# A change to a kernel

A Trainium2 kernel in Tile for eight cores. Each change is traced through the code before it is run; then its result is given, and at the end why.

## The inputs

From the reference program:

~~~python
D_MODEL = 1024
BATCH = 1
SEQ = 512
DEPTH = 2
CHUNK = 64
EPS = 1e-6
ATT_HEAD_DIM = 64
ATT_Q_HEADS = 8
ATT_KV_HEADS = 2
ATT_GROUP = ATT_Q_HEADS // ATT_KV_HEADS
WINDOW = 128
SGU_BLOCK = 128
SGU_GROUPS = 8
SGU_GROUP_DIM = 64
SGU_WIDTH = SGU_GROUPS * SGU_GROUP_DIM
Q_W = ATT_Q_HEADS * ATT_HEAD_DIM
KV_W = ATT_KV_HEADS * ATT_HEAD_DIM
IN_W = Q_W + 2 * KV_W + 2 * SGU_WIDTH
MIX_W = Q_W + SGU_WIDTH
D_FF = 4 * D_MODEL
kernel_name = "hybrid_swa_sink_alibi_gmlp_block"
_drawn_inputs = setup_float32
def setup_float32(seed: int = 0) -> dict:
    key = jax.random.key(0)
    ks = jax.random.split(key, 12)
    f32 = jnp.float32
    x = jax.random.normal(ks[0], (BATCH, SEQ, D_MODEL), f32)
    norm_mix = 1.0 + 0.05 * jax.random.normal(ks[1], (DEPTH, D_MODEL), f32)
    w_in = jax.random.normal(ks[2], (DEPTH, D_MODEL, IN_W), f32) * D_MODEL ** -0.5
    sinks = 0.5 * jax.random.normal(ks[3], (DEPTH, ATT_Q_HEADS), f32)
    w_s = jax.random.normal(ks[4], (DEPTH, SGU_GROUPS, SGU_BLOCK, SGU_BLOCK), f32) * SGU_BLOCK ** -0.5
    b_s = 1.0 + 0.1 * jax.random.normal(ks[5], (DEPTH, SGU_GROUPS, SGU_BLOCK), f32)
    w_o = jax.random.normal(ks[6], (DEPTH, MIX_W, D_MODEL), f32) * MIX_W ** -0.5
    norm_ffn = 1.0 + 0.05 * jax.random.normal(ks[7], (DEPTH, D_MODEL), f32)
    w_up = jax.random.normal(ks[8], (DEPTH, D_MODEL, D_FF), f32) * D_MODEL ** -0.5
    w_down = jax.random.normal(ks[9], (DEPTH, D_FF, D_MODEL), f32) * D_FF ** -0.5
    norm_final = 1.0 + 0.05 * jax.random.normal(ks[10], (D_MODEL,), f32)
    return {"x": x, "norm_mix": norm_mix, "w_in": w_in, "sinks": sinks,
            "w_s": w_s, "b_s": b_s, "w_o": w_o, "norm_ffn": norm_ffn,
            "w_up": w_up, "w_down": w_down, "norm_final": norm_final}
def setup_float32(seed=0):
    import zlib
    import numpy as np
    out = dict(_drawn_inputs(seed))
    spreads = {}
    factors = {'sinks': 6.901}
    for name, (base, spread) in spreads.items():
        noise = np.random.default_rng([zlib.crc32(name.encode()), seed]).standard_normal(out[name].shape)
        drawn = base * np.exp(spread * noise) if base else spread * noise
        out[name] = __import__('jax').numpy.asarray(drawn.astype(out[name].dtype))
    for name, factor in factors.items():
        out[name] = (out[name] * factor).astype(out[name].dtype)
    return out
def setup_inputs():
    return {k: jnp.asarray(v).astype(jnp.bfloat16) for k, v in setup_float32(0).items()}
~~~

## The kernel

This version passes the check below.

~~~python
import numpy as np
import ml_dtypes
import concourse.bass as bass
from concourse import mybir
BF = mybir.dt.bfloat16
F32 = mybir.dt.float32
ALU = mybir.AluOpType
ACTF = mybir.ActivationFunctionType
AX = mybir.AxisListType
C8 = ("core_a", "core_b", "hbm")
NG = 4
F = 72
FS = 65
EPS = 1e-6
GC = 0.7978845608028654
def input_shard_spec():
    return {
        "x": (None, None, C8),
        "norm_mix": (None, C8),
        "norm_ffn": (None, C8),
        "norm_final": (C8,),
        "sinks": (None, C8),
        "w_s": (None, C8, None, None),
        "b_s": (None, C8, None),
        "w_o": (None, None, C8),
        "w_up": (None, None, C8),
        "w_down": (None, C8, None),
    }
def _bias_table():
    q = np.arange(64)[:, None]
    k = np.arange(128)[None, :]
    dist = np.abs(q + 64 - k).astype(np.float32)
    both = np.concatenate([np.concatenate([dist[:, 64:], dist[:, :64]], 1), dist], 0)
    tab = np.zeros((8, 128, 2, 128), np.float32)
    for h in range(8):
        b = -8.0 * (2.0 ** -(h + 1)) * both
        tab[h, :, 0] = b
        first = b.copy()
        first[0:64, 64:128] = -1e31
        tab[h, :, 1] = first
    return tab.reshape(8, 128, 256).astype(ml_dtypes.bfloat16)
class Bank:
    def __init__(self, dt):
        self.dt, self.t, self.idx = dt, None, None
class Op:
    __slots__ = ("fifo", "i", "durs", "fn", "r", "w", "alloc", "free", "g", "bias", "preds", "succs", "prio", "start",
                 "end", "eng", "after", "dma", "inst", "name", "ready")
class Graph:
    def __init__(self):
        self.ops, self.writers = [], {}
    def op(self, name, durs, fn, r=(), w=(), alloc=None, free=(), g=0, after=0.0, dma=0.0, fifo=False):
        o = Op()
        o.fifo = fifo
        durs = DUR.get(name, durs)
        o.i, o.name, o.durs, o.fn, o.r, o.w = len(self.ops), name, durs, fn, list(r), list(w)
        o.alloc, o.free, o.g, o.after, o.dma = alloc, list(free), g, after, dma
        o.inst, o.succs = None, []
        for k in o.w:
            self.writers.setdefault(k, []).append(o)
        self.ops.append(o)
        return o
    def link(self):
        for o in self.ops:
            o.preds = []
            for k in o.r:
                for p in self.writers[k]:
                    if p is not o:
                        o.preds.append(p)
                        p.succs.append(o)
    def schedule(self, stagger, weights):
        for o in reversed(self.ops):
            d = min(o.durs.values()) + (o.dma + 0.9 if o.dma else 0.15)
            o.prio = d + max((s.prio for s in o.succs), default=0.0)
        for o in self.ops:
            o.bias = o.prio - stagger * o.g + weights.get(o.name, 0.0) if o.name not in FIXED else FIXED[o.name]
        free = {"PE": 0.0, "ACT": 0.0, "DVE": 0.0, "POOL": 0.0, "SP": 0.0}
        dma_free, lanes = 0.0, []
        queue = [o for o in self.ops if o.fifo]
        head = {o.i: n for n, o in enumerate(queue)}
        nq = 0
        banks = [0.0] * 8
        missing = {o.i: len(o.preds) for o in self.ops}
        ready, order = [], []
        def arrive(o):
            o.ready = {}
            for e in o.durs:
                t = o.after
                for p in o.preds:
                    hop = 0.02 if p.dma else (0.06 if p.eng == e else (0.2 if p.eng == "PE" else 0.13))
                    t = max(t, p.end + hop)
                o.ready[e] = t
            ready.append(o)
        for o in self.ops:
            if not o.preds:
                arrive(o)
        while ready:
            best = None
            bank_t = min(banks)
            cand = []
            for o in ready:
                e_best = None
                if o.fifo and head[o.i] != nq:
                    continue
                for e, d in o.durs.items():
                    s = max(free[e], o.ready[e])
                    if o.alloc is not None:
                        s = max(s, bank_t)
                    if o.dma and e != "POOL" and len(lanes) >= 8:
                        s = max(s, lanes[-8])
                    if e_best is None or s + d < e_best[0]:
                        e_best = (s + d, s, e)
                cand.append((e_best[1], e_best[2], o))
            lo = min(c[0] for c in cand)
            best = max((c for c in cand if c[0] <= lo + 1e-9), key=lambda c: c[2].bias)
            s, e, o = best
            ready.remove(o)
            o.start, o.eng = s, e
            o.end = s + o.durs[e]
            free[e] = o.end
            if o.alloc is not None:
                b = max((i for i in range(8) if banks[i] <= s + 1e-9), key=lambda i: banks[i])
                o.alloc.idx = b
                banks[b] = 1e9
            for f in o.free:
                banks[f.idx] = o.end + 0.15
            if o.dma:
                ds = max(o.end + (0.45 if e == "POOL" else 0.65), dma_free)
                dma_free = ds + o.dma
                o.end = dma_free + (0.3 if e == "POOL" else 0.95)
                if e != "POOL":
                    lanes.append(o.end)
                if o.fifo:
                    nq += 1
            order.append(o)
            for q in o.succs:
                missing[q.i] -= 1
                if missing[q.i] == 0:
                    arrive(q)
        assert len(order) == len(self.ops)
        order.sort(key=lambda o: (o.start, o.i))
        return max(o.end for o in self.ops), order
DUR = {
    'add': {'DVE': 0.202},
    'bna': {'DVE': 0.075},
    'bns': {'DVE': 0.135},
    'dg': {'DVE': 0.163},
    'dnev': {'ACT': 0.478, 'DVE': 0.6},
    'evA': {'ACT': 0.304, 'DVE': 0.325},
    'evB': {'DVE': 0.258},
    'exp': {'ACT': 0.387},
    'fcp': {'DVE': 0.131, 'ACT': 0.16},
    'gate': {'DVE': 0.196},
    'gel': {'DVE': 0.202},
    'gin': {'DVE': 0.202},
    'hsq': {'ACT': 0.307, 'DVE': 0.202},
    'mev': {'DVE': 0.131, 'ACT': 0.16},
    'npay': {'DVE': 0.196, 'ACT': 0.293},
    'nsq': {'ACT': 0.2, 'DVE': 0.202},
    'osc': {'ACT': 0.198, 'DVE': 0.192},
    'ptev': {'ACT': 0.158, 'DVE': 0.131},
    'qkev': {'ACT': 0.264, 'DVE': 0.198},
    'rbev': {'ACT': 0.158, 'DVE': 0.198},
    'rl': {'DVE': 0.075},
    'rz': {'DVE': 0.335},
    'smax': {'DVE': 0.263},
    'st': {'DVE': 0.077},
    'tanh': {'ACT': 0.2},
    'usq': {'ACT': 0.251},
    'vn': {'DVE': 0.223},
    'vw': {'ACT': 0.147, 'DVE': 0.085, 'POOL': 0.176},
    'wst': {'DVE': 0.25},
    'x0': {'ACT': 0.158, 'DVE': 0.198},
    'trqk': {'PE': 0.14},
    'sc': {'PE': 0.16},
    'trp': {'PE': 0.07},
    'trm': {'PE': 0.07},
    'pv': {'PE': 0.1},
    'nst': {'PE': 0.04},
    'up': {'PE': 1.07},
    'dn': {'PE': 1.07},
    'inA': {'PE': 0.79},
    'inB': {'PE': 0.54},
    'wo': {'PE': 0.54},
    'sum': {'PE': 0.54},
}
FIXED = {"warm": -1e6, "lda": 1e3, "table": 500.0}
STAGGER = 1.0
WEIGHTS = {}
def kernel(tc, ins, outs):
    build(tc, ins, outs)
def build(tc, ins, outs):
    nc = tc.nc
    out = outs[0]
    G = Graph()
    SYNC = mybir.DependencyInfo(mybir.DependencyClass.Sync, mybir.DependencyReason.DATA)
    ET = mybir.EngineType
    import contextlib
    with contextlib.ExitStack() as es:
        kp = es.enter_context(tc.sbuf_pool(name="keep", bufs=1))
        pp = es.enter_context(tc.psum_pool(name="ps", bufs=1))
        def keep(shape, dt, name):
            return kp.tile(shape, dt, name=name, tag=name)
        def lazy(shape, dt, name, tag=None):
            box = []
            def get():
                if not box:
                    box.append(kp.tile(shape, dt, name=name, tag=tag or name))
                return box[0]
            return get
        def engine(o):
            return {"ACT": nc.scalar, "DVE": nc.vector, "POOL": nc.gpsimd, "PE": nc.tensor, "SP": nc.sync}[o.eng]
        XG = {(l, g): keep([128, 8, F], F32, f"xg{l}{g}") for l in range(3) for g in range(NG)}
        XF = {(l, g): keep([128, 8, F], F32, f"xf{l}{g}") for l in range(2) for g in range(NG)}
        MG = {(l, g): keep([128, 8, 128], BF, f"mg{l}{g}") for l in range(2) for g in range(NG)}
        RV = {(l, g): keep([128, 8, 128], BF, f"rv{l}{g}") for l in range(2) for g in range(NG)}
        W_IN = [keep([128, 8, 320], BF, f"win{l}") for l in range(2)]
        W_O = [keep([128, 8, 128], BF, f"wo{l}") for l in range(2)]
        W_UP = [keep([128, 8, 512], BF, f"wup{l}") for l in range(2)]
        W_DN = [keep([128, 4, 1024], BF, f"wdn{l}") for l in range(2)]
        xin = keep([128, NG, 128], BF, "xin")
        gm = keep([128, 2], BF, "gm")
        gf = keep([128, 2], BF, "gf")
        gl = keep([128, 1], BF, "gl")
        bias = keep([128, 2, 128], BF, "bias")
        sink = keep([128, 2], BF, "sink")
        wsl = keep([128, 2, 128], BF, "wsl")
        bsb = keep([128, 2], BF, "bsb")
        ident = keep([128, 128], BF, "ident")
        ones = keep([128, 128], BF, "ones")
        zeroT = keep([64, 64], BF, "zeroT")
        mhalf = keep([128, 1], F32, "mhalf")
        gm32 = keep([128, 2], F32, "gm32")
        gf32 = keep([128, 2], F32, "gf32")
        gl32 = keep([128, 1], F32, "gl32")
        bs32 = keep([128, 2], F32, "bs32")
        sk32 = keep([128, 2], F32, "sk32")
        WST = keep([128, 2, 128], BF, "wst")
        TSC = {(l, g): keep([128, 129], F32, f"tsc{l}{g}") for l in range(2) for g in range(NG)}
        btab = nc.inline_tensor(_bias_table(), name="alibi_bias")
        cc_box, sems, gates = [], [], []
        def PE(name, dur, fn, **kw):
            return G.op(name, {"PE": dur}, lambda o: fn(), **kw)
        def load(name, dma, dst, src, key, after=0.0, eng="SP"):
            def run(o):
                to, frm = dst, src
                if callable(src):
                    to, frm = src()
                    to = dst if to is None else to
                d = engine(o).dma_start(out=to, in_=frm)
                done = [q for q in gates if q.end <= o.start]
                if after > 0 and done:
                    gate = max(done, key=lambda q: q.end)
                    tc.add_manual_dep(d.ins, gate.inst.ins.name, SYNC, reason="load order")
                return d
            return G.op(name, {eng: {"ldp": 1.41, "ldd": 0.46}.get(name, 0.38)}, run, w=[key], after=after, dma=dma, fifo=eng == "SP")
        def send(name, dst, src_fn, key_in, key_out, g, cols=None, a2a=False):
            def run(o):
                cc, s = cc_box[0], sems.pop()
                if a2a:
                    inc = cc.remote_dma_broadcast_einops(dst[:], src_fn()[:], remote_sem=s, rearrange="R p S f -> S p R f")
                else:
                    d = dst[:] if cols is None else dst[:, :, 0:cols]
                    inc = cc.remote_dma_broadcast_einops(d, src_fn()[:], remote_sem=s, repeat="R p f -> S p R f")
                cc.wait_inc(s, inc, acquire=[dst[:]])
            return G.op(name, {"POOL": 0.06}, run, r=key_in, w=[key_out], g=g, dma=0.74)
        def win_segment(l, i, eng):
            pid = get_pid(eng)
            kvh = pid // 4
            src = ins["w_in"][l].rearrange("(k p) n -> p k n", p=128)
            off = (pid * 64, kvh * 64 + 512, kvh * 64 + 640, pid * 64 + 768, pid * 64 + 1280)[i]
            return W_IN[l][:, :, i * 64:(i + 1) * 64], src[:, :, bass.ds(off, 64)]
        def win_key(l, i):
            return ("winA", l) if i < 3 else ("winB", l)
        load("ld", 0.74, xin[:], ins["x"][0].rearrange("(n p) d -> p n d", p=128), "xin")
        pids = {}
        def get_pid(eng):
            if eng not in pids:
                pids[eng] = (nc.scalar if eng == "ACT" else nc.sync).partition_id()
            return pids[eng]
        load("lda", 0.11, gm[:], ins["norm_mix"].rearrange("l d -> d l"), "gm", eng="ACT")
        load("lda", 0.06, sink[:], ins["sinks"].rearrange("l o -> o l").to_broadcast([128, 2]), "sink", eng="ACT")
        G.op("table", {"ACT": 1.28}, lambda o: None, after=0.01)
        for i in range(5):
            load("ldp" if i == 0 else "ldd", 0.73, None, lambda i=i: win_segment(0, i, "SP"), win_key(0, i))
        load("ldd", 0.18, bias[:].rearrange("p a b -> p (a b)"),
             lambda: (None, btab[bass.ds(get_pid("SP"), 1)].rearrange("a p f -> p (a f)")), "bias")
        for name, dma, dst, src in (("wsl", 0.37, wsl, ins["w_s"].rearrange("l o i j -> i (l o) j")),
                                    ("bsb", 0.11, bsb, ins["b_s"].rearrange("l o i -> i (l o)")),
                                    ("gf", 0.11, gf, ins["norm_ffn"].rearrange("l d -> d l"))):
            load("ld", dma, dst[:], src, name, 4.5)
        def load_wo(l, after):
            for half in range(2):
                load("ld", 0.74, W_O[l][half * 64:(half + 1) * 64],
                     ins["w_o"][l][half * 512:(half + 1) * 512, :].rearrange("(k p) n -> p k n", p=64), ("wo", l),
                     after + half * 1.4 if after else 0.0)
        def load_wup(l, after, step=1.4):
            src = ins["w_up"][l].rearrange("(k p) n -> p k n", p=128)
            for i in range(4):
                load("ld", 0.77, W_UP[l][:, i * 2:i * 2 + 2], src[:, i * 2:i * 2 + 2], ("wup", l), after + step * i)
        def load_wdn(l, after, step=1.4):
            src = ins["w_down"][l].rearrange("(k p) n -> p k n", p=128)
            for i in range(4):
                load("ld", 0.77, W_DN[l][:, i], src[:, i], ("wdn", l), after + step * i)
        load_wo(0, 7.0)
        load_wup(0, 9.0, 1.0)
        load_wdn(0, 13.0, 1.2)
        load("ld", 0.06, gl[:], ins["norm_final"].rearrange("(d o) -> d o", o=1), "gl", 17.5)
        t = 18.0
        for i in range(5):
            load("ldp" if i == 0 else "ldd", 0.73, None, lambda i=i: win_segment(1, i, "SP"), win_key(1, i), t)
            t += 1.4
        load_wo(1, t)
        load_wup(1, t + 3)
        load_wdn(1, t + 9)
        def c_ident(o):
            nc.gpsimd.memset(ident[:], 0.0)
            return nc.gpsimd.affine_select(out=ident[:], in_=ident[:], compare_op=ALU.not_equal, fill=1.0, base=0,
                                           pattern=[[-1, 128]], channel_multiplier=1)
        G.op("c", {"POOL": 0.6}, c_ident, w=["ident"])
        def c_const(o):
            nc.vector.memset(ones[:], 1.0)
            nc.vector.memset(zeroT[:], 0.0)
            nc.vector.memset(mhalf[:], -0.5)
            for l in range(2):
                nc.vector.memset(WST[64:128, l, 0:64], 0.0)
        G.op("c", {"DVE": 0.6}, c_const, w=["ones", "zeroT", "mhalf", "wst_z"])
        wb = Bank(F32)
        def warm():
            for i in range(4):
                j = nc.tensor.matmul(wb.t[:, 0:128], lhsT=ones[:], rhs=ones[:], start=True, stop=True)
            return j
        for i in range(14):
            PE("warm", 0.43, warm, r=["ones"], w=["warm"], alloc=wb if i == 0 else None, free=[wb] if i == 13 else [])
        def castop(dst, src, kin, kout, after=0.0):
            G.op("cast", {"DVE": 0.07}, lambda o: nc.vector.tensor_copy(dst, src), r=[kin], w=[kout], after=after)
        castop(gm32[:], gm[:], "gm", "gm32")
        castop(gf32[:], gf[:], "gf", "gf32", 12.0)
        castop(gl32[:], gl[:], "gl", "gl32", 26.0)
        G.op("cast", {"DVE": 0.07}, lambda o: nc.vector.tensor_scalar(
            out=bs32[:], in0=bsb[:], scalar1=0.5, scalar2=None, op0=ALU.mult), r=["bsb"], w=["bs32"], after=11.5)
        def c_sink(o):
            nc.vector.tensor_scalar(out=sk32[:], in0=sink[:], scalar1=-1.0, scalar2=None, op0=ALU.mult)
            for l in range(2):
                for g in range(NG):
                    nc.vector.tensor_copy(TSC[l, g][:, 128:129], sk32[:, l:l + 1])
        G.op("c", {"DVE": 0.8}, c_sink, r=["sink"], w=["sk32"])
        for l in range(2):
            b = Bank(BF)
            PE("tr", 0.1, lambda b=b, l=l: nc.tensor.transpose(b.t[:, 0:128], wsl[:, l, :], ident[:]),
               r=["wsl", "ident"], w=[("wsp", l)], alloc=b, after=10.8)
            def wsc(o, b=b, l=l):
                nc.vector.tensor_scalar(out=WST[0:64, l, :], in0=b.t[0:64, 0:128], scalar1=0.5, scalar2=None, op0=ALU.mult)
                return nc.vector.tensor_scalar(out=WST[64:128, l, 64:128], in0=b.t[64:128, 64:128], scalar1=0.5,
                                               scalar2=None, op0=ALU.mult)
            G.op("wst", {"DVE": 0.3}, wsc, r=[("wsp", l), "wst_z"], w=[("wst", l)], free=[b])
        X = {}
        def pow_op(name, src, src_key, out_key, tag, g):
            r = lazy([128, 1], F32, tag)
            G.op(name, {"POOL": 0.51}, lambda o: nc.gpsimd.tensor_tensor(out=r()[:], in0=src()[:], in1=mhalf[:], op=ALU.pow),
                 r=[src_key, "mhalf"], w=[out_key], g=g)
            return r
        def mean_sq(tag, buf, key, g):
            st = lazy([128, 1], F32, tag)
            G.op("st", {"DVE": 0.08}, lambda o: nc.vector.tensor_reduce(
                out=st()[:], in_=buf[:, :, 64:65].rearrange("p r o -> p (r o)"), axis=AX.X, op=ALU.add),
                r=[key], w=[("st", tag)], g=g)
            return st
        def norm_send(x, xkey, gain, gkey, dst, okey, g, tag, final=False):
            sq = lazy([128, 128], BF, f"sq{tag}", f"sq{g}")
            pay = lazy([128, FS], F32, f"pay{tag}")
            b = Bank(F32)
            G.op("nsq", {"ACT": 0.21}, lambda o: nc.scalar.activation(sq()[:], x()[:], ACTF.Square)
                 if o.eng == "ACT" else nc.vector.tensor_tensor(out=sq()[:], in0=x()[:], in1=x()[:], op=ALU.mult),
                 r=[xkey], w=[("sq", tag)], g=g)
            PE("nst", 0.06, lambda: nc.tensor.matmul(b.t[:, 0:1], lhsT=sq()[:], rhs=ones[:, 0:1], start=True, stop=True),
               r=[("sq", tag), "ones"], w=[("sps", tag)], alloc=b, g=g)
            G.op("nstat", {"DVE": 0.07}, lambda o: nc.vector.tensor_scalar(
                out=pay()[:, 64:65], in0=b.t[:, 0:1], scalar1=1.0 / 1024, scalar2=EPS / 8, op0=ALU.mult, op1=ALU.add),
                r=[("sps", tag)], w=[("pay", tag)], free=[b], g=g)
            def scaled(o, dst_ap):
                if o.eng == "DVE":
                    return nc.vector.tensor_scalar(out=dst_ap, in0=x()[:], scalar1=gain, scalar2=None, op0=ALU.mult)
                return nc.scalar.activation(dst_ap, x()[:], ACTF.Copy, scale=gain)
            if not final:
                G.op("npay", {"DVE": 0.2, "ACT": 0.3}, lambda o: scaled(o, pay()[:, 0:64].bitcast(BF)),
                     r=[xkey, gkey], w=[("pay", tag)], g=g)
            else:
                xb = lazy([128, 128], BF, f"xb{tag}")
                b2 = Bank(BF)
                G.op("npay", {"DVE": 0.2, "ACT": 0.3}, lambda o: scaled(o, xb()[:]), r=[xkey, gkey], w=[("xb", tag)], g=g)
                PE("tr", 0.09, lambda: nc.tensor.transpose(b2.t[:, 0:128], xb()[:], ident[:]),
                   r=[("xb", tag)], w=[("xbt", tag)], alloc=b2, g=g)
                G.op("fcp", {"DVE": 0.14, "ACT": 0.2}, lambda o: copy(o, pay()[:, 0:64].bitcast(BF), b2.t[:, 0:128]),
                     r=[("xbt", tag)], w=[("pay", tag)], free=[b2], g=g)
            send("sx", dst, pay, [("pay", tag)], okey, g, cols=FS)
        def copy(o, dst, src):
            if o.eng == "ACT":
                return nc.scalar.copy(dst, src)
            return (nc.gpsimd if o.eng == "POOL" else nc.vector).tensor_copy(dst, src)
        for g in range(NG):
            b2 = Bank(BF)
            PE("tr", 0.09, lambda b2=b2, g=g: nc.tensor.transpose(b2.t[:, 0:128], xin[:, g, :], ident[:]),
               r=["xin", "ident"], w=[("x0p", g)], alloc=b2, g=g)
            x0 = lazy([128, 128], F32, f"x0_{g}")
            G.op("x0", {"DVE": 0.16, "ACT": 0.2}, lambda o, b2=b2, x0=x0: copy(o, x0()[:], b2.t[:, 0:128]),
                 r=[("x0p", g)], w=[("x", 0, g)], free=[b2], g=g)
            X[g] = (x0, ("x", 0, g))
            norm_send(x0, ("x", 0, g), gm32[:, 0:1], "gm32", XG[0, g], ("xg", 0, g), g, f"i{g}")
        QKV, QKT = {}, {}
        def s0(l, g):
            T = f"{l}{g}"
            st = mean_sq(f"stg{T}", XG[l, g], ("xg", l, g), g)
            r = pow_op("pow", st, ("st", f"stg{T}"), ("r", l, g), f"r{T}", g)
            xk = lambda k: XG[l, g][:, k, 0:64].bitcast(BF)
            ba, bb = Bank(F32), Bank(F32)
            def proj(b, c0, n):
                for k in range(8):
                    i = nc.tensor.matmul(b.t[:, 0:n], lhsT=xk(k), rhs=W_IN[l][:, k, c0:c0 + n], start=(k == 0), stop=(k == 7))
                return i
            PE("inA", 0.78, lambda: proj(ba, 0, 192), r=[("xg", l, g), ("winA", l)], w=[("qkvp", l, g)], alloc=ba, g=g)
            PE("inB", 0.52, lambda: proj(bb, 192, 128), r=[("xg", l, g), ("winB", l)], w=[("uvp", l, g)], alloc=bb, g=g)
            qkv = lazy([128, 192], BF, f"qkv{T}")
            QKV[l, g] = qkv
            def ev(o):
                if o.eng == "ACT":
                    return nc.scalar.activation(qkv()[:], ba.t[:, 0:192], ACTF.Copy, scale=r()[:])
                return nc.vector.tensor_scalar(out=qkv()[:], in0=ba.t[:, 0:192], scalar1=r()[:], scalar2=None, op0=ALU.mult)
            G.op("evA", {"ACT": 0.33, "DVE": 0.28}, ev, r=[("qkvp", l, g), ("r", l, g)], w=[("qkv", l, g)], free=[ba], g=g)
            uv = lazy([128, 128], F32, f"uv{T}", f"uv{g}")
            usq = lazy([128, 128], F32, f"usq{T}", f"usq{g}")
            G.op("evB", {"DVE": 0.2}, lambda o: nc.vector.tensor_scalar(
                out=uv()[:], in0=bb.t[:, 0:128], scalar1=r()[:], scalar2=None, op0=ALU.mult),
                r=[("uvp", l, g), ("r", l, g)], w=[("uv", l, g)], g=g)
            G.op("usq", {"ACT": 0.3}, lambda o: nc.scalar.activation(usq()[:], bb.t[:, 0:128], ACTF.Square, scale=r()[:]),
                 r=[("uv", l, g)], w=[("usq", l, g)], free=[bb], g=g)
            bt = Bank(BF)
            def tqk():
                nc.tensor.transpose(bt.t[0:64, 0:128], qkv()[:, 0:64], ident[:])
                return nc.tensor.transpose(bt.t[0:64, 128:256], qkv()[:, 64:128], ident[:])
            PE("trqk", 0.16, tqk, r=[("qkv", l, g), "ident"], w=[("qkp", l, g)], alloc=bt, g=g)
            qk = lazy([64, 256], BF, f"qk{T}")
            QKT[l, g] = qk
            G.op("qkev", {"DVE": 0.26, "ACT": 0.3}, lambda o: copy(o, qk()[:], bt.t[0:64, 0:256]),
                 r=[("qkp", l, g)], w=[("qk", l, g)], free=[bt], g=g)
            bsx = Bank(F32)
            def scores():
                prev = zeroT[:] if g == 0 else QKT[l, g - 1]()[:, 192:256]
                nc.tensor.matmul(bsx.t[0:64, 0:64], lhsT=qk()[:, 0:64], rhs=qk()[:, 128:192], start=True, stop=True)
                nc.tensor.matmul(bsx.t[0:64, 64:128], lhsT=qk()[:, 0:64], rhs=prev, start=True, stop=True)
                return nc.tensor.matmul(bsx.t[64:128, 0:128], lhsT=qk()[:, 64:128], rhs=qk()[:, 128:256], start=True, stop=True)
            PE("sc", 0.15, scores, r=[("qk", l, g), "zeroT"] + ([("qk", l, g - 1)] if g else []), w=[("scp", l, g)], alloc=bsx, g=g)
            t_ = TSC[l, g]
            nm = lazy([128, 1], F32, f"nm{T}")
            G.op("smax", {"DVE": 0.21}, lambda o: nc.vector.tensor_tensor_reduce(
                out=t_[:, 0:128], in0=bsx.t[:, 0:128], in1=bias[:, 1 if g == 0 else 0, :], scale=-0.125,
                scalar=sk32[:, l:l + 1], op0=ALU.add, op1=ALU.min, accum_out=nm()[:]),
                r=[("scp", l, g), "bias", "sk32"], w=[("t", l, g)], free=[bsx], g=g)
            p = lazy([128, 129], BF, f"p{T}", f"p{g}")
            ls = lazy([128, 1], F32, f"ls{T}")
            rl = lazy([128, 1], F32, f"rl{T}")
            G.op("exp", {"ACT": 0.38}, lambda o: nc.scalar.activation(
                p()[:], t_[:], ACTF.Exp, bias=nm()[:], scale=-1.0, accum_out=ls()[:]),
                r=[("t", l, g)], w=[("p", l, g)], g=g)
            G.op("rl", {"DVE": 0.07}, lambda o: nc.vector.reciprocal(rl()[:], ls()[:]), r=[("p", l, g)], w=[("rl", l, g)], g=g)
            bp = Bank(BF)
            PE("trp", 0.09, lambda: nc.tensor.transpose(bp.t[:, 0:128], p()[:, 0:128], ident[:]),
               r=[("p", l, g)], w=[("ptp", l, g)], alloc=bp, g=g)
            pT = lazy([128, 128], BF, f"pT{T}", f"pT{g}")
            G.op("ptev", {"DVE": 0.15, "ACT": 0.2}, lambda o: copy(o, pT()[:], bp.t[:, 0:128]),
                 r=[("ptp", l, g)], w=[("pT", l, g)], free=[bp], g=g)
            bo = Bank(F32)
            vkeys = []
            if g:
                vw = lazy([128, 64], BF, f"vw{T}", f"vw{g}")
                for lo, src, k in ((0, qkv, ("qkv", l, g)), (64, QKV[l, g - 1], ("qkv", l, g - 1))):
                    G.op("vw", {"POOL": 0.18, "DVE": 0.11, "ACT": 0.16}, lambda o, lo=lo, src=src: copy(
                        o, vw()[lo:lo + 64, :], src()[lo:lo + 64, 128:192]), r=[k], w=[("vw", l, g)], g=g)
                vkeys = [("vw", l, g)]
            def pv():
                n, v0 = (128, vw()[:]) if g else (64, qkv()[0:64, 128:192])
                nc.tensor.matmul(bo.t[0:64, 0:64], lhsT=pT()[0:n, 0:64], rhs=v0, start=True, stop=True)
                return nc.tensor.matmul(bo.t[64:128, 0:64], lhsT=pT()[:, 64:128], rhs=qkv()[:, 128:192], start=True, stop=True)
            PE("pv", 0.12, pv, r=[("pT", l, g)] + vkeys, w=[("op", l, g)], alloc=bo, g=g)
            mx = lazy([128, 128], BF, f"mx{T}", f"mx{g}")
            def sc_o(o):
                if o.eng == "DVE":
                    return nc.vector.tensor_scalar(out=mx()[:, 0:64], in0=bo.t[:, 0:64], scalar1=rl()[:], scalar2=None, op0=ALU.mult)
                return nc.scalar.activation(mx()[:, 0:64], bo.t[:, 0:64], ACTF.Copy, scale=rl()[:])
            G.op("osc", {"DVE": 0.14, "ACT": 0.25}, sc_o, r=[("op", l, g), ("rl", l, g)], w=[("mx", l, g)], free=[bo], g=g)
            G.op("gin", {"DVE": 0.2}, lambda o: nc.vector.scalar_tensor_tensor(
                out=usq()[:], in0=usq()[:], scalar=1.0 / 0.044715, in1=uv()[:], op0=ALU.add, op1=ALU.mult),
                r=[("usq", l, g)], w=[("gin", l, g)], g=g)
            th = lazy([128, 128], F32, f"th{T}", f"th{g}")
            G.op("tanh", {"ACT": 0.2}, lambda o: nc.scalar.activation(th()[:], usq()[:], ACTF.Tanh, scale=GC * 0.044715),
                 r=[("gin", l, g)], w=[("th", l, g)], g=g)
            g2 = lazy([128, 128], F32, f"g2{T}", f"g2{g}")
            G.op("gel", {"DVE": 0.2}, lambda o: nc.vector.scalar_tensor_tensor(
                out=g2()[:], in0=th()[:], scalar=1.0, in1=uv()[:], op0=ALU.add, op1=ALU.mult),
                r=[("th", l, g)], w=[("g2", l, g)], g=g)
            bst = lazy([128, 6], F32, f"bst{T}")
            mv = lazy([128, 2], F32, f"mv{T}")
            ve = lazy([128, 1], F32, f"ve{T}")
            G.op("bns", {"DVE": 0.14}, lambda o: nc.vector.bn_stats(bst()[:], g2()[:, 64:128]), r=[("g2", l, g)], w=[("bst", l, g)], g=g)
            G.op("bna", {"DVE": 0.08}, lambda o: nc.vector.bn_aggr(mv()[:], bst()[:]), r=[("bst", l, g)], w=[("mv", l, g)], g=g)
            G.op("ve", {"DVE": 0.07}, lambda o: nc.vector.tensor_scalar(
                out=ve()[:], in0=mv()[:, 1:2], scalar1=4 * EPS, scalar2=None, op0=ALU.add), r=[("mv", l, g)], w=[("ve", l, g)], g=g)
            rs = pow_op("pow", ve, ("ve", l, g), ("rs", l, g), f"rs{T}", g)
            vn = lazy([128, 64], BF, f"vn{T}", f"vn{g}")
            G.op("vn", {"DVE": 0.14}, lambda o: nc.vector.tensor_scalar(
                out=vn()[:], in0=g2()[:, 64:128], scalar1=mv()[:, 0:1], scalar2=rs()[:], op0=ALU.subtract, op1=ALU.mult),
                r=[("rs", l, g)], w=[("vn", l, g)], g=g)
            bg = Bank(F32)
            PE("gmm", 0.05, lambda: nc.tensor.matmul(bg.t[:, 0:64], lhsT=WST[:, l, :], rhs=vn()[:], start=True, stop=True),
               r=[("vn", l, g), ("wst", l)], w=[("gp", l, g)], alloc=bg, g=g)
            G.op("gate", {"DVE": 0.14}, lambda o: nc.vector.scalar_tensor_tensor(
                out=mx()[:, 64:128], in0=bg.t[:, 0:64], scalar=bs32[:, l:l + 1], in1=g2()[:, 0:64], op0=ALU.add, op1=ALU.mult),
                r=[("gp", l, g), "bs32"], w=[("mx", l, g)], free=[bg], g=g)
            bm = Bank(BF)
            PE("trm", 0.09, lambda: nc.tensor.transpose(bm.t[:, 0:128], mx()[:], ident[:]),
               r=[("mx", l, g)], w=[("mp", l, g)], alloc=bm, g=g)
            mpay = lazy([128, 128], BF, f"mpay{T}")
            G.op("mev", {"DVE": 0.15, "ACT": 0.2}, lambda o: copy(o, mpay()[:], bm.t[:, 0:128]),
                 r=[("mp", l, g)], w=[("mpay", l, g)], free=[bm], g=g)
            send("sm", MG[l, g], mpay, [("mpay", l, g)], ("mg", l, g), g)
        def s1(l, g):
            b = Bank(F32)
            def mm():
                for k in range(8):
                    i = nc.tensor.matmul(b.t[:, 0:128], lhsT=W_O[l][:, k, :], rhs=MG[l, g][:, k, :], start=(k == 0), stop=(k == 7))
                return i
            PE("wo", 0.52, mm, r=[("mg", l, g), ("wo", l)], w=[("wop", l, g)], alloc=b, g=g)
            x, xkey = X[g]
            x1 = lazy([128, 128], F32, f"x1_{l}{g}")
            k1 = ("x1", l, g)
            G.op("add", {"DVE": 0.2}, lambda o: nc.vector.tensor_tensor(out=x1()[:], in0=b.t[:, 0:128], in1=x()[:], op=ALU.add),
                 r=[("wop", l, g), xkey], w=[k1], free=[b], g=g)
            X[g] = (x1, k1)
            norm_send(x1, k1, gf32[:, l:l + 1], "gf32", XF[l, g], ("xf", l, g), g, f"f{l}{g}")
        def s2(l, g):
            T = f"{l}{g}"
            xf = XF[l, g]
            st = mean_sq(f"stf{T}", xf, ("xf", l, g), g)
            r = pow_op("pow", st, ("st", f"stf{T}"), ("rf", l, g), f"rf{T}", g)
            dg = lazy([128, 128], BF, f"dg{T}", f"dg{g}")
            G.op("dg", {"DVE": 0.14}, lambda o: nc.vector.tensor_scalar(
                out=dg()[:], in0=ident[:], scalar1=r()[:], scalar2=None, op0=ALU.mult), r=[("rf", l, g)], w=[("dg", l, g)], g=g)
            br = Bank(F32)
            PE("rb", 0.07, lambda: nc.tensor.matmul(br.t[:, 0:128], lhsT=ones[:], rhs=dg()[:], start=True, stop=True),
               r=[("dg", l, g), "ones"], w=[("rbp", l, g)], alloc=br, g=g)
            rb = lazy([128, 128], F32, f"rb{T}", f"rb{g}")
            G.op("rbev", {"ACT": 0.2, "DVE": 0.2}, lambda o: copy(o, rb()[:], br.t[:, 0:128]),
                 r=[("rbp", l, g)], w=[("rb", l, g)], free=[br], g=g)
            h = lazy([128, 4, 128], BF, f"h{T}", f"h{g}")
            for pr in range(2):
                b = Bank(F32)
                def up(pr=pr, b=b):
                    for f in range(2):
                        for k in range(8):
                            c = (pr * 2 + f) * 128
                            i = nc.tensor.matmul(b.t[:, f * 128:(f + 1) * 128], lhsT=W_UP[l][:, k, c:c + 128],
                                                 rhs=xf[:, k, 0:64].bitcast(BF), start=(k == 0), stop=(k == 7))
                    return i
                PE("up", 1.04, up, r=[("xf", l, g), ("wup", l)], w=[("upp", l, g, pr)], alloc=b, g=g)
                rz = lazy([128, 2, 128], BF, f"rz{T}{pr}", f"rz{g}{pr}")
                G.op("rz", {"DVE": 0.34}, lambda o, b=b, rz=rz: nc.vector.scalar_tensor_tensor(
                    out=rz()[:], in0=b.t[:, 0:256].rearrange("p (f t) -> p f t", f=2), scalar=0.0,
                    in1=rb()[:].unsqueeze(1).to_broadcast([128, 2, 128]), op0=ALU.max, op1=ALU.mult),
                    r=[("upp", l, g, pr), ("rb", l, g)], w=[("rz", l, g, pr)], free=[b], g=g)
                def sqr(o, pr=pr, rz=rz):
                    if o.eng == "ACT":
                        return nc.scalar.activation(h()[:, pr * 2:pr * 2 + 2, :], rz()[:], ACTF.Square)
                    return nc.vector.tensor_tensor(out=h()[:, pr * 2:pr * 2 + 2, :], in0=rz()[:], in1=rz()[:], op=ALU.mult)
                G.op("hsq", {"ACT": 0.31, "DVE": 0.21}, sqr, r=[("rz", l, g, pr)], w=[("h", l, g)], g=g)
            snd = lazy([128, 8, 128], BF, f"snd{T}", f"snd{g}")
            for half in range(2):
                b = Bank(F32)
                def down(half=half, b=b):
                    for d in range(4):
                        for f in range(4):
                            c = (half * 4 + d) * 128
                            i = nc.tensor.matmul(b.t[:, d * 128:(d + 1) * 128], lhsT=W_DN[l][:, f, c:c + 128],
                                                 rhs=h()[:, f, :], start=(f == 0), stop=(f == 3))
                    return i
                PE("dn", 1.04, down, r=[("h", l, g), ("wdn", l)], w=[("dnp", l, g, half)], alloc=b, g=g)
                G.op("dnev", {"ACT": 0.55, "DVE": 0.6}, lambda o, half=half, b=b: copy(
                    o, snd()[:, half * 4:half * 4 + 4, :].rearrange("p a b -> p (a b)"), b.t[:]),
                    r=[("dnp", l, g, half)], w=[("snd", l, g)], free=[b], g=g)
            send("sr", RV[l, g], snd, [("snd", l, g)], ("rv", l, g), g, a2a=True)
        def s3(l, g):
            b = Bank(F32)
            def mm():
                for k in range(8):
                    i = nc.tensor.matmul(b.t[:, 0:128], lhsT=ident[:], rhs=RV[l, g][:, k, :], start=(k == 0), stop=(k == 7))
                return i
            PE("sum", 0.52, mm, r=[("rv", l, g)], w=[("sump", l, g)], alloc=b, g=g)
            x, xkey = X[g]
            x2 = lazy([128, 128], F32, f"x2_{l}{g}")
            k2 = ("x2", l, g)
            G.op("add", {"DVE": 0.2}, lambda o: nc.vector.tensor_tensor(out=x2()[:], in0=b.t[:, 0:128], in1=x()[:], op=ALU.add),
                 r=[("sump", l, g), xkey], w=[k2], free=[b], g=g)
            X[g] = (x2, k2)
            if l == 0:
                norm_send(x2, k2, gm32[:, 1:2], "gm32", XG[1, g], ("xg", 1, g), g, f"g{l}{g}")
            else:
                norm_send(x2, k2, gl32[:, 0:1], "gl32", XG[2, g], ("xg", 2, g), g, f"g{l}{g}", final=True)
        def s4(g):
            xg = XG[2, g]
            st = mean_sq(f"sto{g}", xg, ("xg", 2, g), g)
            r = pow_op("pow", st, ("st", f"sto{g}"), ("ro", g), f"ro{g}", g)
            ob = lazy([128, 8, 128], BF, f"o{g}", f"snd{g}")
            for h0, h1, durs in ((0, 6, {"DVE": 0.4}), (6, 8, {"ACT": 0.34})):
                def fin(o, h0=h0, h1=h1):
                    src = xg[:, h0:h1, 0:64].bitcast(BF)
                    if o.eng == "ACT":
                        return nc.scalar.activation(ob()[:, h0:h1, :], src, ACTF.Copy, scale=r()[:])
                    return nc.vector.tensor_scalar(out=ob()[:, h0:h1, :], in0=src, scalar1=r()[:], scalar2=None, op0=ALU.mult)
                G.op("fin", durs, fin, r=[("ro", g)], w=[("o", g)], g=g)
            G.op("st_out", {"SP": 0.38}, lambda o: nc.sync.dma_start(
                out=out[0, g * 128:(g + 1) * 128, :], in_=ob()[:].rearrange("p a b -> p (a b)")),
                r=[("o", g)], w=[("out", g)], g=g, dma=0.74)
        for l in range(2):
            for s in (s0, s1, s2, s3):
                for g in range(NG):
                    s(l, g)
        for g in range(NG):
            s4(g)
        G.link()
        span, order = G.schedule(STAGGER, WEIGHTS)
        print("model makespan", span)
        es.enter_context(tc.manual_schedule(engines={ET.PE, ET.Activation, ET.DVE, ET.Pool, ET.SP}))
        cc = es.enter_context(tc.collective(replica_groups=[list(range(8))], sems=36,
                                            shared_outs=[t[:] for d in (XG, XF, MG, RV) for t in d.values()]))
        cc_box.append(cc)
        sems.extend(cc.sems)
        for o in order:
            if o.alloc is not None:
                a = o.alloc
                a.t = pp.tile([128, 512] if a.dt == F32 else [128, 1024], a.dt, name=f"ps{a.idx}", tag=f"ps{a.idx}")
            _n0 = nc.next_id() if False else None
            o.inst = o.fn(o)
            print("OP", o.name, o.eng, o.g, round(o.start,3), round(o.end,3), getattr(getattr(o.inst,'ins',None),'name',None), o.durs[o.eng])
            if o.eng in ("PE", "ACT", "DVE") and not o.dma and o.inst is not None:
                gates.append(o)
~~~

## The check

Each version is built for the chip and then run in the instruction-level simulator with its race detector on. The run must end, and the outputs must be finite and agree with the reference within bounds. A version can fail by a data race, a semaphore race, a deadlock, NaN or inf, wrong values, a read of memory that it has not written, or a refusal by the build. The simulator fills memory that was never written with NaN and refuses most reads of bytes that still belong to an earlier tile. Tile gives a tile its slot at its first write; tiles of one tag take their slots in the order in which the code first writes them, while other ready work may be reordered; a deadlock over slots is found when the kernel is built. The race detector takes semaphore waits and drains, with what follows from them, as order. Queue order serves between TensorE's matmuls and transposes, except in the row-tile case below; on another engine it does not order a compute instruction's write after an earlier compute instruction's read, whatever the distance. It also counts as data races, when nothing orders them, two engines on one PSUM bank and 32-partition quadrant, reads included; two matmuls from different row tiles of one tiling mode into one bank and quadrant; and two Pool instructions in which different Q7 cores both read or both write the same 16 partitions, the cores being counted from each operand's start partition. A wait on an engine's compute instruction covers its earlier compute instructions. Most reads of SBUF or PSUM bytes last written under another tensor's name are refused, padding included.

## Change 1, to the kernel above

~~~diff
--- before.py
+++ after.py
@@ -43,14 +43,14 @@
     def __init__(self, dt):
         self.dt, self.t, self.idx = dt, None, None
 class Op:
-    __slots__ = ("fifo", "i", "durs", "fn", "r", "w", "alloc", "free", "g", "bias", "preds", "succs", "prio", "start",
+    __slots__ = ("fifo", "sk", "dur", "i", "durs", "fn", "r", "w", "alloc", "free", "g", "bias", "preds", "succs", "prio", "start",
                  "end", "eng", "after", "dma", "inst", "name", "ready")
 class Graph:
     def __init__(self):
-        self.ops, self.writers = [], {}
+        self.ops, self.writers, self.stage = [], {}, "init"
     def op(self, name, durs, fn, r=(), w=(), alloc=None, free=(), g=0, after=0.0, dma=0.0, fifo=False):
         o = Op()
-        o.fifo = fifo
+        o.fifo, o.sk = fifo, self.stage
         durs = DUR.get(name, durs)
         o.i, o.name, o.durs, o.fn, o.r, o.w = len(self.ops), name, durs, fn, list(r), list(w)
         o.alloc, o.free, o.g, o.after, o.dma = alloc, list(free), g, after, dma
@@ -67,18 +67,35 @@
                     if p is not o:
                         o.preds.append(p)
                         p.succs.append(o)
-    def schedule(self, stagger, weights):
+    def priorities(self):
         for o in reversed(self.ops):
             d = min(o.durs.values()) + (o.dma + 0.9 if o.dma else 0.15)
             o.prio = d + max((s.prio for s in o.succs), default=0.0)
+    def schedule(self, plan):
+        stages, kinds, loads = plan
         for o in self.ops:
-            o.bias = o.prio - stagger * o.g + weights.get(o.name, 0.0) if o.name not in FIXED else FIXED[o.name]
+            o.bias = FIXED[o.name] if o.name in FIXED else o.prio + stages.get(o.sk, 0.0) + kinds.get(o.name, 0.0)
+        ticks, fills, dense = {}, [], sum(o.name in ("up", "dn") for o in self.ops)
+        for i, t in loads.items():
+            self.ops[i].after = t
+        def pe_clock(t):
+            n = int((t + PHASE) / TICK)
+            if ticks.get(n - 1, 0.0) < 3060:
+                return 1.625
+            return 1.0 if ticks.get(n - 2, 0.0) >= 3060 else 0.8125
+        def pe_count(t, dur, cols):
+            end = t + dur
+            while t < end - 1e-9:
+                n = int((t + PHASE) / TICK + 1e-9)
+                e = min(end, (n + 1) * TICK - PHASE)
+                ticks[n] = ticks.get(n, 0.0) + cols * (e - t) / dur
+                t = e
         free = {"PE": 0.0, "ACT": 0.0, "DVE": 0.0, "POOL": 0.0, "SP": 0.0}
         dma_free, lanes = 0.0, []
         queue = [o for o in self.ops if o.fifo]
         head = {o.i: n for n, o in enumerate(queue)}
         nq = 0
-        banks = [0.0] * 8
+        banks = [0.0] * 7
         missing = {o.i: len(o.preds) for o in self.ops}
         ready, order = [], []
         def arrive(o):
@@ -113,12 +130,29 @@
             lo = min(c[0] for c in cand)
             best = max((c for c in cand if c[0] <= lo + 1e-9), key=lambda c: c[2].bias)
             s, e, o = best
+            assert s < 1e6, "no free bank"
             ready.remove(o)
             o.start, o.eng = s, e
-            o.end = s + o.durs[e]
+            o.dur = o.durs[e]
+            if e == "PE":
+                gap = s - free["PE"]
+                if gap > 0.4 and dense:
+                    f, stop = free["PE"], s - 0.15 - 0.15 * gap
+                    n, t = 0, f
+                    while t < stop:
+                        d = 256 / 1950 * pe_clock(t)
+                        pe_count(t, d, 256)
+                        n, t = n + 1, t + d
+                    fills.append((f, n))
+                if o.name in ("up", "dn"):
+                    dense -= 1
+                cols = 1950 * o.dur
+                o.dur *= pe_clock(s)
+                pe_count(s, o.dur, cols)
+            o.end = s + o.dur
             free[e] = o.end
             if o.alloc is not None:
-                b = max((i for i in range(8) if banks[i] <= s + 1e-9), key=lambda i: banks[i])
+                b = max((i for i in range(7) if banks[i] <= s + 1e-9), key=lambda i: banks[i])
                 o.alloc.idx = b
                 banks[b] = 1e9
             for f in o.free:
@@ -137,6 +171,7 @@
                 if missing[q.i] == 0:
                     arrive(q)
         assert len(order) == len(self.ops)
+        self.fills = fills
         order.sort(key=lambda o: (o.start, o.i))
         return max(o.end for o in self.ops), order
 DUR = {
@@ -183,9 +218,133 @@
     'wo': {'PE': 0.54},
     'sum': {'PE': 0.54},
 }
-FIXED = {"warm": -1e6, "lda": 1e3, "table": 500.0}
-STAGGER = 1.0
-WEIGHTS = {}
+PHASE, TICK = 8.72, 3.4133
+FIXED = {"lda": 1e3, "table": 500.0}
+PLAN = ({'00s0': 10.5,
+  '00s1': -2.2,
+  '00s2': 9.6,
+  '00s3': 3.9,
+  '01s0': -0.2,
+  '01s1': 13.2,
+  '01s2': -0.5,
+  '01s3': 0.4,
+  '02s0': -0.2,
+  '02s1': 2.8,
+  '02s2': 4.4,
+  '02s3': -9.4,
+  '03s0': -2.0,
+  '03s1': 22.5,
+  '03s2': -6.0,
+  '03s3': -10.7,
+  '10s0': 8.9,
+  '10s1': 10.3,
+  '10s2': -2.7,
+  '10s3': -1.3,
+  '11s0': -0.8,
+  '11s1': 6.7,
+  '11s2': -2.9,
+  '11s3': 6.9,
+  '12s0': -7.1,
+  '12s1': 0.4,
+  '12s2': -0.4,
+  '12s3': -9.3,
+  '13s0': -6.6,
+  '13s1': 0.2,
+  '13s2': -2.9,
+  '13s3': -6.9,
+  'init': 6.6,
+  'o0': 0.6,
+  'o1': -14.3,
+  'o2': 0.4,
+  'o3': -12.2},
+ {'add': -6.3,
+  'bna': 7.3,
+  'bns': -0.8,
+  'c': -2.4,
+  'cast': 2.7,
+  'dg': -0.4,
+  'dn': 1.4,
+  'dnev': -2.3,
+  'evA': -0.8,
+  'evB': -10.3,
+  'exp': 1.1,
+  'fcp': -2.1,
+  'fin': -1.1,
+  'gate': 6.0,
+  'gel': 4.5,
+  'gin': 10.4,
+  'gmm': -6.1,
+  'hsq': 14.4,
+  'inA': -3.4,
+  'inB': 5.5,
+  'lda': 6.8,
+  'ldd': 1.6,
+  'ldp': 2.8,
+  'mev': 5.1,
+  'npay': 1.0,
+  'nsq': 0.4,
+  'nst': 3.9,
+  'nstat': 3.1,
+  'osc': -6.4,
+  'pow': -1.6,
+  'ptev': 6.8,
+  'pv': 16.3,
+  'qkev': 1.6,
+  'rb': 8.8,
+  'rbev': 4.9,
+  'rl': -1.0,
+  'rz': 6.2,
+  'sc': 10.3,
+  'sm': -1.7,
+  'smax': -3.1,
+  'sr': -7.9,
+  'st': -9.7,
+  'st_out': 2.3,
+  'sum': 0.4,
+  'sx': 7.6,
+  'table': -11.3,
+  'tanh': 7.6,
+  'tr': 12.3,
+  'trm': 3.0,
+  'trp': 1.3,
+  'trqk': 8.4,
+  'up': 0.3,
+  'usq': 5.6,
+  've': 6.9,
+  'vn': 1.9,
+  'vw': -7.0,
+  'wo': -0.9,
+  'wst': 0.6,
+  'x0': 5.0},
+ {10: 4.4,
+  11: 5.1,
+  12: 2.7,
+  13: 2.0,
+  14: 1.7,
+  15: 2.5,
+  16: 2.5,
+  17: 2.8,
+  18: 5.0,
+  19: 4.3,
+  20: 12.4,
+  21: 11.9,
+  22: 16.5,
+  23: 17.1,
+  24: 21.4,
+  25: 11.3,
+  26: 14.2,
+  27: 23.3,
+  28: 19.7,
+  29: 23.7,
+  30: 20.6,
+  31: 24.2,
+  32: 21.8,
+  33: 22.7,
+  34: 14.6,
+  35: 15.2,
+  36: 29.0,
+  37: 30.1,
+  38: 30.3})
 def kernel(tc, ins, outs):
     build(tc, ins, outs)
 def build(tc, ins, outs):
@@ -227,6 +386,7 @@
         bsb = keep([128, 2], BF, "bsb")
         ident = keep([128, 128], BF, "ident")
         ones = keep([128, 128], BF, "ones")
+        wide = keep([128, 256], BF, "wide")
         zeroT = keep([64, 64], BF, "zeroT")
         mhalf = keep([128, 1], F32, "mhalf")
         gm32 = keep([128, 2], F32, "gm32")
@@ -319,18 +479,12 @@
         G.op("c", {"POOL": 0.6}, c_ident, w=["ident"])
         def c_const(o):
             nc.vector.memset(ones[:], 1.0)
+            nc.vector.memset(wide[:], 1.0)
             nc.vector.memset(zeroT[:], 0.0)
             nc.vector.memset(mhalf[:], -0.5)
             for l in range(2):
                 nc.vector.memset(WST[64:128, l, 0:64], 0.0)
         G.op("c", {"DVE": 0.6}, c_const, w=["ones", "zeroT", "mhalf", "wst_z"])
-        wb = Bank(F32)
-        def warm():
-            for i in range(4):
-                j = nc.tensor.matmul(wb.t[:, 0:128], lhsT=ones[:], rhs=ones[:], start=True, stop=True)
-            return j
-        for i in range(14):
-            PE("warm", 0.43, warm, r=["ones"], w=["warm"], alloc=wb if i == 0 else None, free=[wb] if i == 13 else [])
         def castop(dst, src, kin, kout, after=0.0):
             G.op("cast", {"DVE": 0.07}, lambda o: nc.vector.tensor_copy(dst, src), r=[kin], w=[kout], after=after)
         castop(gm32[:], gm[:], "gm", "gm32")
@@ -621,18 +775,26 @@
         for l in range(2):
             for s in (s0, s1, s2, s3):
                 for g in range(NG):
+                    G.stage = f"{l}{g}{s.__name__}"
                     s(l, g)
         for g in range(NG):
+            G.stage = f"o{g}"
             s4(g)
         G.link()
-        span, order = G.schedule(STAGGER, WEIGHTS)
+        G.priorities()
+        span, order = G.schedule(PLAN)
         print("model makespan", span)
         es.enter_context(tc.manual_schedule(engines={ET.PE, ET.Activation, ET.DVE, ET.Pool, ET.SP}))
         cc = es.enter_context(tc.collective(replica_groups=[list(range(8))], sems=36,
                                             shared_outs=[t[:] for d in (XG, XF, MG, RV) for t in d.values()]))
         cc_box.append(cc)
         sems.extend(cc.sems)
+        fills = list(G.fills)
+        filler = pp.tile([128, 512], F32, name="filler", tag="filler")
         for o in order:
+            while fills and (fills[0][0], 0) <= (o.start, o.eng == "PE"):
+                for _ in range(fills.pop(0)[1]):
+                    nc.tensor.matmul(filler[:, 0:256], lhsT=ones[:], rhs=wide[:], start=True, stop=True)
             if o.alloc is not None:
                 a = o.alloc
                 a.t = pp.tile([128, 512] if a.dt == F32 else [128, 1024], a.dt, name=f"ps{a.idx}", tag=f"ps{a.idx}")
~~~

### Trace

1. The hunks in order.
- `Op` gains slots `sk` and `dur`; `Graph` gains `stage`.
- `priorities()` is split out; `schedule(plan)` takes biases by stage and by kind, and overrides `after` for ops 10 to 38.
- `pe_clock`/`pe_count` model the PE clock; `banks` shrinks from 8 to 7.
- PE ops get a scaled `o.dur`; PE gaps over 0.4 append `(f, n)` to `fills`.
- `FIXED` loses "warm"; `PLAN` replaces `STAGGER` and `WEIGHTS`.
- New SBUF tile `wide` [128, 256] BF, memset in `c_const`.
- The `warm` ops and their bank `wb` are removed.
- Stage names are set in the build loops.
- A PSUM tile `filler` [128, 512] F32 is added, and filler matmuls are issued in the emission loop.

2. Slots and attributes. `o.fifo, o.sk = fifo, self.stage` and `o.dur = o.durs[e]` both use names now in `__slots__`. `priorities()` runs after `link()`, so `succs` exist. The emission print uses `o.durs[o.eng]`, which is still present. Nothing breaks in plain Python.

3. Do indices 10 to 38 name the loads intended? Counting creation order: 0 xin, 1 gm, 2 sink, 3 table, 4–8 the five `W_IN[0]` segments, 9 bias, 10 wsl, 11 bsb, 12 gf, 13–14 `W_O[0]`, 15–18 `W_UP[0]`, 19–22 `W_DN[0]`, 23 gl, 24–28 `W_IN[1]`, 29–30 `W_O[1]`, 31–34 `W_UP[1]`, 35–38 `W_DN[1]`. All 29 entries are loads. Times that are not monotone only delay later queue entries, since `head[o.i] != nq` keeps the fifo order. The `run` closure still tests its original `after`, which affects only the optional gate dependency. Data dependencies remain tracked by Tile.

4. PSUM space. Seven tags `ps0` to `ps6`, each 2 KiB per partition (512 × 4 or 1024 × 2), plus `filler` at 512 × 4 = 2048 bytes, make 8 banks = 16 KiB. It fits exactly. The filler bank is touched by TensorE alone, so no second engine meets it there. Its output of 256 fp32 columns is 1 KiB, inside one bank, and each matmul starts a fresh group. `wide` adds 512 bytes per partition; a small growth.

5. Can seven banks stall the model? `assert s < 1e6` would stop the build if no bank were free. An op that allocates is held until a release appears, and ops that free need no bank of their own in most chains. The loop picks the smallest start, so releasing ops go first while they are ready. The printed code does not settle every instant of the plan, but nothing shows the assertion firing.

6. Removed block. The `warm` ops read `ones` and had `r=["ones"]`, so the scheduler could place them only after `c_const` had ended. Removing them removes that predecessor edge. The new filler matmuls are not ops: they have no `r`, no preds, and are placed only by the time `f` in `fills`.

7. Which `f` does the first fill carry? `free["PE"]` begins at 0.0. The first PE op needs at least `xin` and `ident`, for the `tr` ops on `xin`; the other early PE candidates, such as the `wsl` transposes, have `after=10.8`. The `xin` load ends in the model at 0.38 + 0.65 + 0.74 + 0.95 = 2.72, plus a hop of 0.02, so s ≈ 2.74. Then `gap = s - free["PE"]` is about 2.74, above 0.4. `dense` counts all `up` and `dn` ops: 2 layers × 4 groups × 4 = 32, nonzero.

8. Count for that fill. `f = 0.0`; `stop` = 2.74 − 0.15 − 0.41 = 2.18. Each `d` is 256 / 1950 × 1.625 = 0.213, since no earlier tick holds 3060 columns. The loop runs t = 0, 0.213, … 2.13, giving n = 11. So `fills[0] = (0.0, 11)`.

9. Where is it emitted? Suspicion: does the emission loop reach it before `c_const`? `order.sort(key=lambda o: (o.start, o.i))` puts op 0, the `xin` load, first: SP is free at 0.0 and its ready time is 0.0, so `o.start` = 0.0, `o.eng` = "SP". The test is `(fills[0][0], 0) <= (o.start, o.eng == "PE")`, that is (0.0, 0) <= (0.0, False). False equals 0, so the tuples are equal and the test is true.

10. Consequence of step 9. Before any op's `fn` has run, eleven copies of `nc.tensor.matmul(filler[:, 0:256], lhsT=ones[:], rhs=wide[:], ...)` are traced. The only writers of these bytes are `nc.vector.memset(ones[:], 1.0)` and `nc.vector.memset(wide[:], 1.0)` in `c_const`, whose index is higher than op 0 and which is therefore traced later. Could dependency tracking repair that? It orders accesses by the sequence in which they are traced, so the later memset becomes a write after read; no edge makes the matmul wait for the memset. `keep` calls only `kp.tile`, which writes nothing, and no slot exists before a first write.

11. A middle fill and the last one. Later fills start at a `free["PE"]` above 2.7, when `c_const` (start 0.0) has been traced. Those read written operands and go into a private bank. The fault is confined to the first fill, but that fill is issued on every run.

12. Would discarding the filler's result matter? The `filler` bank is never read by another op, so wrong values would not reach an output. The read itself of unwritten `ones` and `wide` is what the check names.

13. Weighing. The bank assertion of step 5 is only possible. The unwritten operands of step 10 are certain, follow from the tuple equality at time 0.0, and are met by the first instruction traced in the emission loop. The forecast is a failure by reading memory not yet written, whether reported when the tile without a slot is read or in simulation; a report as a build refusal is the nearest alternative.

Verdict before the run: it reads memory that it has not written, or goes out of bounds (chance of passing: 5 in 100).

### Result

The version read memory that it had not written, or went out of bounds.

~~~text
concourse.bass_interp.WorkerFailure: Worker process crashed during simulation: 1 (exit code 1), 2 (exit code 1), 3 (exit code 1), 4 (exit code 1), 5 (exit code 1), 6 (exit code 1), 7 (exit code 1)
Worker 1 raised RuntimeError: Attempt to read data for sbuf tensor ones_153 (id: 59) accessed memory that's uninitialized
(The other workers' errors are in this exception's `raised`, and on stderr.)
~~~

## Trying a fix

Steps 9 and 10 of the trace found this fault. Worker 1's `ones_153` (id 59) is the `lhsT=ones[:]` of the first fill. The first fill must be traced after `c_const`, which a strict test achieves, since every op starting at 0.0 then precedes it.

~~~diff
--- before.py
+++ after.py
@@ -793,5 +793,5 @@
         filler = pp.tile([128, 512], F32, name="filler", tag="filler")
         for o in order:
-            while fills and (fills[0][0], 0) <= (o.start, o.eng == "PE"):
+            while fills and (fills[0][0], 0) < (o.start, o.eng == "PE"):
                 for _ in range(fills.pop(0)[1]):
                     nc.tensor.matmul(filler[:, 0:256], lhsT=ones[:], rhs=wide[:], start=True, stop=True)
~~~

`c_const` has no predecessor and starts at 0.0 on an idle DVE, so both memsets are traced before a fill at 0.0, and the matmuls wait for them. A fill still precedes the PE op that ends its gap. Seven banks plus `filler` remain 8. The new plan's reordering could hide a second fault, but its keys and bank order keep writes before reads, so a pass is likely. Chance of passing: 90 in 100.

The patched version passed the check.

The run confirms that `<` cures this fault: the fill at 0.0 is traced after `c_const`, and Tile then has the write first. It also shows that no second fault stopped this version; it was not run on a chip. All fills and their counts stay. What is given up is a first fill free of any wait: its matmuls now start only after the memsets of `ones` and `wide`.

## Why change 1 failed

The rule, from the code and Tile's tracing order, is that a memset traced later gives an earlier read no data to wait for. In the first kernel `warm` was an op with `r=["ones"]`, so its matmuls were always emitted after `c_const`.

On a chip likely only the checker objects: `start=True` overwrites, no printed line reads `filler`, and a matmul's only output is that bank.

The trace in hindsight. The forecast was right, and by the right cause. Steps 9 and 10 decided it, with the first fill at time 0.0 from steps 7 and 8.

Steps 7 and 8 are false in their times: 2.72, 2.74 and 2.18 leave out the `gm` load. Its `lda` bias of 1e3 schedules it before `xin`, and it holds `dma_free` until 0.38 + 0.65 + 0.11 = 1.14. The `xin` load therefore ends at 1.14 + 0.74 + 0.95 = 2.83, the first PE op starts at 2.85, and `stop` is 2.27. The gap still exceeds 0.4 and the count is still 11, so the forecast does not change.

The result settles two doubts. Simulation was reached, so the assertion left open in step 5 did not fire in this version. The fault was reported there and not as a build refusal, the alternative kept in step 13. The message names `ones`; that `wide` was equally unwritten rests on the code. The patched version leaves the modelled schedule as it was, seven banks included, and it passed.

To carry over. When filler instructions are emitted outside a kernel's own dependency lists, placed only by modelled time, check ties in that time, time zero included, and confirm that the writers of their operands are traced first.
